# A change to a kernel

A Trainium2 kernel in raw Bass. Each change is traced through the code before it is run; then its result is given, and at the end why.

## The inputs

From the reference program:

~~~python
D_MODEL = 1024
BATCH = 1
SEQ = 512
DEPTH = 2
EPS = 1e-6
D_FF = 2816
GLA_HEADS = 4
GLA_DK = 128
GLA_DV = 256
GLA_GATE_RANK = 16
GLA_GATE_TAU = 16.0
GLA_CHUNK = 64
GLA_QK = GLA_HEADS * GLA_DK
GLA_V = GLA_HEADS * GLA_DV
SSD_HEADS = 16
SSD_HEADDIM = 64
SSD_STATE = 128
SSD_GROUPS = 2
SSD_CONV = 4
SSD_CHUNK = 128
SSD_INNER = SSD_HEADS * SSD_HEADDIM
SSD_BC = SSD_GROUPS * SSD_STATE
SSD_CONV_CH = SSD_INNER + 2 * SSD_BC
HY_IN_SIZES = (GLA_QK, GLA_QK, GLA_V, GLA_V, GLA_GATE_RANK, SSD_INNER, SSD_CONV_CH, SSD_HEADS)
HY_IN_WIDTH = 2 * GLA_QK + 2 * GLA_V + GLA_GATE_RANK + SSD_INNER + SSD_CONV_CH + SSD_HEADS
MIX_WIDTH = GLA_V + SSD_INNER
DSA_HEADS = 16
DSA_Q_RANK = 256
DSA_LATENT = 128
DSA_VDIM = 64
IDX_HEADS = 16
IDX_DIM = 64
TOPK_MAX = 256
Q_BLOCK = 128
REL_BUCKETS = 32
REL_MAX_DIST = 128
kernel_name = 'hybrid_gla_ssd_dsa_macaron'
~~~

The reference program's inputs, by name, type and shape:

~~~text
x: float32 [1, 512, 1024]
ffn_norm_g: float32 [2, 2, 1024]
ffn_w_gate: float32 [2, 2, 1024, 2816]
ffn_w_up: float32 [2, 2, 1024, 2816]
ffn_w_down: float32 [2, 2, 2816, 1024]
mix_norm_g: float32 [2, 1024]
hy_w_in: float32 [1, 1024, 5664]
gla_w_gate2: float32 [1, 16, 512]
gla_b_gate: float32 [1, 512]
gla_norm_g: float32 [1, 1024]
ssd_conv_w: float32 [1, 4, 1536]
ssd_conv_b: float32 [1, 1536]
ssd_dt_bias: float32 [1, 16]
ssd_a_log: float32 [1, 16]
ssd_d: float32 [1, 16]
ssd_norm_g: float32 [1, 1024]
hy_w_out: float32 [1, 2048, 1024]
dsa_w_dq: float32 [1, 1024, 256]
dsa_q_norm_g: float32 [1, 256]
dsa_w_uq: float32 [1, 256, 2048]
dsa_w_dkv: float32 [1, 1024, 128]
dsa_kv_norm_g: float32 [1, 128]
dsa_w_uv: float32 [1, 16, 128, 64]
dsa_w_o: float32 [1, 1024, 1024]
idx_w_q: float32 [1, 256, 1024]
idx_w_k: float32 [1, 1024, 64]
idx_ln_g: float32 [1, 64]
idx_ln_b: float32 [1, 64]
idx_w_w: float32 [1, 1024, 16]
rel_bias: float32 [32, 16]
final_norm_g: float32 [1024]
~~~

## The kernel

This version passes the check below. Parts that the changes do not touch are left out, as marked.

~~~python
from contextlib import ExitStack
import concourse.bass as bass
from concourse import mybir
F32 = mybir.dt.float32
F32R = mybir.dt.float32r
I32 = mybir.dt.int32
I8 = mybir.dt.int8
ALU = mybir.AluOpType
ACT = mybir.ActivationFunctionType
KB = 1024
P = 128
TOK = 512
D = 1024
KT = D // P
TT = TOK // P
# ... lines 16 to 18 left out
GH, GDK, GDV, GRANK, GTAU = 4, 128, 256, 16, 16.0
GVT = GH * GDV // P
SH, SHD, SN, SG, TAPS = 16, 64, 128, 2, 4
SI = SH * SHD
XT = (SI + 2 * SG * SN) // P
# ... lines 24 to 26 left out
HY_Z = HY_G + GRANK
HY_XBC = HY_Z + SI
# ... lines 29 to 31 left out
AH, AL, AV, AQR = 16, 128, 64, 256
# ... lines 33 to 35 left out
LAG, RING = 4, 8
SKEW = 16
EARLY = TT * AH - 8
MASKED, TAKEN = -1e30, -3e38
SLOTS = 4
# ... lines 41 to 43 left out
def build_program(nc, a, out):
    ctx = ExitStack()
    with ctx:
        def sb(name, shape, dt=F32):
            return ctx.enter_context(nc.sbuf_tensor(name, shape, dt))
        def sem(name):
            return ctx.enter_context(nc.semaphore(name))
        x = sb("x", [P, KT, TOK])
        H0 = nc.sbuf_base
        h_hi = sb("h_hi", [P, KT, TOK], F32R)
        h_lo = sb("h_lo", [P, KT, TOK], F32R)
# ... lines 55 to 57 left out
        ident = sb("ident", [P, P])
        ones = sb("ones", [P, P])
        sq = sb("sq", [P, 4, TOK])
        rs = sb("rs", [P, 4, 16])
        rms_rows = sb("rms_rows", [P, TOK])
        gains = sb("gains", [P, 176])
        pcols = sb("pcols", [P, 16])
        ps = ctx.enter_context(nc.psum_tensor("ps", [P, 8, 512], F32))
# ... lines 66 to 68 left out
        def at(name, shape, kb, dt=F32):
            return nc.alloc_sbuf_tensor_at(name, shape, dt, offset=A0 + int(kb * KB))
# ... lines 71 to 92 left out
        tri = at("tri", [P, P], 99)
# ... lines 94 to 97 left out
        xbc = at("xbc", [P, XT, TOK], 0)
        z_gate_tiles = at("z_gate_tiles", [P, SI // P, TOK], 24)
        acum_rows = at("acum_rows", [P, 2, SH, P], 40)
# ... lines 101 to 109 stand in the diff
        ysq = at("ysq", [P, KT, TOK], 80)
        rgrp = at("rgrp", [P, SG, TOK], 72)
        xgrp = at("xgrp", [P, SG, TOK], 76)
        toks = at("toks", [P, 2, TT, SH], 98)
        wtok = at("wtok", [P, 2, 2, SH], 98.5)
        acum_dram = nc.dram_tensor("acum_scratch", (SH, TOK), F32).ap()
        bias_rows = at("bias_rows", [P, AH, TOK], 64)
        att_q = at("att_q", [P, AH, TOK], 0)
# ... lines 118 to 137 left out
        stat = at("stat", [P, 4, 8], 99.5)
# ... lines 139 to 145 left out
        NU = {"ffn": 2 * FT + 3 * KT, "mix0": 1 + 8 + 2 * GVT + KT + SI // P + XT + KT, "mix1": 18}
        NX = {"ffn": 3 * KT, "mix0": 2 * KT, "mix1": KT}
        UB, XB, un, xn = {}, {}, 0, KT
# ... lines 149 to 153 left out
        OPS, NORMS, XNORM = {}, {}, {}
# ... lines 155 to 175 left out
        Z_BANKS = (1, 6, 7)
        def SPREAD_BANK(st):
            return 7 if st.startswith("ffn") else 3
        GAIN = {st: KT * int(st[3]) if st.startswith("ffn") else 32 + KT * int(st[3]) for st in STAGES}
# ... lines 180 to 189 left out
        hi_ready, lo_ready, unit_used = sem("hi_ready"), sem("lo_ready"), sem("unit_used")
        consts_ready, iota_ready, mask_steps = sem("consts_ready"), sem("iota_ready"), sem("mask_steps")
        par_landed, cols_landed = sem("par_landed"), sem("cols_landed")
        x_landed = [sem("x_landed_low"), sem("x_landed_high")]
        ffn_gain_landed, ffn_gain_turned = sem("ffn_gain_landed"), sem("ffn_gain_turned")
# ... lines 195 to 201 stand in the diff
        r_silu, z_silu = sem("r_silu"), sem("z_silu")
        wg2_landed = sem("wg2_landed")
        silu_done, mul_done, ahi_done, alo_done = sem("silu_done"), sem("mul_done"), sem("ahi_done"), sem("alo_done")
        sq_ready, sq_added, ss_done = sem("sq_ready"), sem("sq_added"), sem("ss_done")
        rsq_steps, rstd_ready, bc_done = sem("rsq_steps"), sem("rstd_ready"), sem("bc_done")
        omul_done, ohi_done, opnd_ready = sem("omul_done"), sem("ohi_done"), sem("opnd_ready")
# ... lines 208 to 216 left out
        s_dt, s_dta, s_acum, s_scr, s_tok, s_tokev = (sem(n) for n in ("s_dt", "s_dta", "s_acum", "s_scr", "s_tok", "s_tokev"))
        s_acb = [sem("s_acb_even"), sem("s_acb_odd")]
# ... lines 219 to 225 stand in the diff
        d_raw, d_kx, d_cen, d_kc, d_sq, d_ss, d_rs, d_bc = (sem("d_" + n) for n in ("raw", "index_k_raw", "cen", "index_k_centred", "sq", "ss", "rs", "bc"))
        d_mul, d_hi, d_ql, d_kv, d_kn, d_dup, d_tr, d_trev = (sem("d_" + n) for n in ("mul", "hi", "ql", "kv", "index_k", "dup", "tr", "trev"))
        d_tile, d_ix, d_relu, d_acc = sem("d_tile"), sem("d_ix"), sem("d_relu"), sem("d_acc")
        a_log, a_max, a_exp, a_rec, a_nrm, a_tr, a_pt, a_pv, a_o = (sem("a_" + n) for n in (
            "log", "max", "exp", "rec", "nrm", "tr", "probs_T", "pv", "o"))
# ... lines 231 to 236 stand in the diff
        GB_B, GB_N, GB_CB, GB_SN, GB_Q, GB_KV, GB_F, GB_CW = 48, 52, 60, 72, 80, 82, 83, 128
        block = ctx.enter_context(nc.Block())
        @block.sync
        def _(sp):
            def load(n, i, srcs):
                if n >= SLOTS or not isinstance(i, int):
                    sp.wait_ge(lo_ready, n - SLOTS + 1 + 4 * i)
                for dst, src in srcs:
                    sp.dma_start(dst, src).then_inc(raw_landed[n % SLOTS], 16)
# ... lines 246 to 249 left out
            def columns(n, w, c0, tiles, kt=KT):
                with sp.Fori(0, tiles // 4) as i:
                    for j in range(4):
                        load(n + j, i, [(slot(n + j, kt), w[:, :, bass.ds(i * (4 * P) + (c0 + j * P), P)])])
                return n + tiles
# ... lines 255 to 284 left out
            for st in STAGES:
                n = UB[st]
                if st.startswith("ffn"):
                    q = int(st[3])
                    g_src, u_src, d_src = (kp(w[q // 2, q % 2]) for w in (wg, wu, wd))
                    for f0, nf in PHASES:
# ... lines 291 to 301 left out
                        n = columns(n + 2 * nf, d_src[:, f0:f0 + nf, :], 0, KT, nf)
                elif st == "mix0":
                    w = kp(w_in)
                    s0 = slot(n)
                    load(n, 0, [(s0[:, :, 0:32], w[:, :, HY_G:HY_G + 32]),
                                (s0[:, :, 32:64], w[:, :, HY_G:HY_G + 32]),
                                (s0[:, :, DT0:DT0 + SH], w[:, :, HY_DT:HY_DT + SH]),
                                (s0[:, :, DT0 + SH:P], w[:, :, HY_Z:HY_Z + P - DT0 - SH])])
                    n = columns(n + 1, w, HY_Q, 8)
                    for j in range(8):
                        k, c0 = 2 * (j % 4), HY_V + 512 * (j // 4)
                        load(n + j, 0, [(slot(n + j, 2, 512), w[:, k:k + 2, c0:c0 + 512])])
# ... lines 314 to 320 stand in the diff
                    dkv, iw, ww = kp(a["dsa_w_dkv"][0]), kp(a["idx_w_k"][0]), kp(a["idx_w_w"][0])
                    for j in range(2):
# ... lines 323 to 330 left out
                    n = columns(n + 10, kp(a["dsa_w_o"][0]), 0, KT)
# ... lines 332 to 337 left out
        def _(pool):
            pool.memset(ones[:, :], 1.0).then_inc(consts_ready, 1)
            pool.memset(ident[:, :], 0.0).then_inc(consts_ready, 1)
# ... lines 341 to 346 left out
            pool.wait_ge(x_upd, 2 * KT)
            pool.dma_start(line_dram, line[:, :].rearrange("h (o c) -> h o c", o=1).to_broadcast([AH, SKEW, LINE])).then_inc(l_scr, 16)
            if "mix0" in STAGES:
                pool.wait_ge(x_upd, XB["mix0"])
# ... lines 351 to 354 left out
                pool.dma_start(acum_dram, dt_tmp[DT0:DT0 + SH, 2, :]).then_inc(s_scr, 16)
                pool.wait_ge(s_scr, 16)
# ... lines 357 to 363 stand in the diff
            if "mix1" in STAGES:
                pool.wait_ge(x_upd, XB["ffn1"] if "mix0" in STAGES else KT)
                pool.wait_ge(l_scr, 16)
                for j, p0 in enumerate(range(0, P, SKEW)):
                    pool.wait_ge(unit_used, UB["ffn1"] + 7 * (j + 1))
                    lines = bass.AP(tensor=line_dram.tensor, offset=P - 1 - p0, ap=[[LINE - 1, SKEW], [SKEW * LINE, AH], [1, TOK]])
# ... lines 370 to 377 left out
                for r in range(TT * AH):
                    w = P * (r // AH + 1)
                    pool.wait_ge(a_rec, r + 1)
                    q = r % RING
                    pool.tensor_scalar(probs[:, q, 0:w], probs[:, q, 0:w], stat[:, 2, q:q + 1], 1.0,
                                       ALU.mult, ALU.mult).then_inc(a_nrm, 1)
        @block.scalar
        def _(act):
            def produce_hi(n, i=0):
                if n >= NUNITS:
                    return
                s = n % SLOTS
                act.wait_ge(raw_landed[s], LAND[n] + 16 * i)
                if n >= SLOTS:
                    act.wait_ge(unit_used, n - SLOTS + 1 + 4 * i)
                act.activation(w_hi[:, s, :], w_raw[:, s, :], ACT.Copy).then_inc(hi_ready, 1)
            def next_x(st, xc, m):
                act.wait_ge(x_upd, xc + m + 1)
                if st in GAIN:
                    act.activation(h_hi[:, m, :], x[:, m, :], ACT.Copy,
                                   scale=gains[:, GAIN[st] + m:GAIN[st] + m + 1]).then_inc(ohi_done, 1)
# ... lines 399 to 450 left out
            def mix0(nxt):
# ... lines 452 to 475 left out
                for s in range(8):
                    if s % 4 == 3:
                        for i, c in enumerate(V_ORDER):
# ... lines 479 to 482 left out
                            act.activation(gla_v[:, c, 512 * (s // 4):512 * (s // 4) + 512], ps[:, 4 + c, :], ACT.Copy,
                                           scale=rs[:, 1, c:c + 1]).then_inc(v_half_out, 1)
# ... lines 485 to 489 left out
                act.activation(gla_chunk_decay[:, :, :], gla_sums[:, :, :].rearrange("p h (c t) -> p h c t", t=P)[:, :, :, P - 1], ACT.Exp,
                               scale=1.0 / GTAU).then_inc(g_dec, 1)
# ... lines 492 to 499 left out
                act.activation(dt_tmp[R, 0, :], dt_tmp[R, 0, :], ACT.Exp, scale=-1.0).then_inc(s_dt, 1)
                act.wait_ge(s_dt, 2)
                act.activation(dt_tmp[R, 0, :], dt_tmp[R, 0, :], ACT.Ln, bias=1.0).then_inc(s_dt, 1)
                act.activation(pcols[R, 10:11], pcols[R, 9:10], ACT.Exp).then_inc(s_dt, 1)
                for c in range(TT):
                    act.wait_ge(g_o, c + 1)
                    for b in range(2):
                        act.activation(gla_vT[:, 4 * b:4 * b + 4, c * P:(c + 1) * P],
                                       ps[:, 2 + b, :].rearrange("p (m t) -> p m t", m=4), ACT.Copy).then_inc(g_oev, 1)
# ... lines 509 to 516 left out
                n0 = UB["mix0"] + 25
                for m in range(KT):
                    act.wait_ge(h_normed, m + 1)
# ... lines 520 to 528 stand in the diff
                    act.activation(ssd_attn[:, c % 2, :, :], ssd_attn[:, c % 2, :, :], ACT.Exp).then_inc(s_pexp, 1)
                    act.wait_ge(s_wd, c + 1)
                    act.activation(wt[:, 0, :], wt[:, 0, :], ACT.Exp).then_inc(s_w, 1)
                    act.activation(wt[:, 1, :], acum_chunk[:, :, P - 1], ACT.Exp).then_inc(s_ea, 1)
                    act.wait_ge(s_ea, 2 * c + 1)
                    act.activation(acum_chunk, acum_chunk, ACT.Exp).then_inc(s_ea, 1)
                zu = n0 + XT
                def z_gate(m):
# ... lines 537 to 566 stand in the diff
                    act.activation(ysq[:, m, :], xbc[:, m, :], ACT.Square).then_inc(sq_ready, 1)
                n0 = UB["mix0"] + NU["mix0"] - KT
                for m in range(KT):
                    produce_hi(n0 + m + SLOTS)
                    if m == 0:
                        act.wait_ge(bc_done, NORMS["ssd"] + 1)
                        act.activation(rgrp[:, :, :], ps[:, 0:SG, :], ACT.Copy).then_inc(grp_ready, 1)
                    if m:
                        next_x(nxt, XB["mix0"] + KT, m - 1)
                next_x(nxt, XB["mix0"] + KT, KT - 1)
            def mix1(nxt):
# ... lines 578 to 580 left out
                for t in range(1, 4):
                    act.wait_ge(tile_out, 4 + T1 + t)
                    act.activation(sq[:, t - 1, :], q_latent_raw[:, t - 1, :] if t < 3 else kv_raw[:, :], ACT.Square).then_inc(d_raw, 1)
# ... lines 584 to 592 left out
                def q_out(t):
# ... lines 594 to 597 left out
                    dst = index_q[:, t, :] if t < KT else att_q[:, t - KT, :]
                    act.activation(dst, ps[:, 4 + (T1 + t) % 4, :], ACT.Copy,
                                   scale=1.0 if t < KT else float(AL) ** -0.5).then_inc(tile_out, 1)
# ... lines 601 to 613 left out
                NR = TT * AH
# ... lines 615 to 623 left out
                def values_out(k):
                    b, half = k // 2, k % 2
# ... lines 626 to 652 left out
                n0 = n + NU["mix1"] - KT
# ... lines 654 to 685 left out
        def _(dve):
            def produce_lo(n, i=0):
                if n >= NUNITS:
                    return
                s = n % SLOTS
                dve.wait_ge(hi_ready, n + 1 + 4 * i)
                dve.tensor_tensor(w_lo[:, s, :], w_raw[:, s, :], w_hi[:, s, :].bitcast(F32),
                                  ALU.subtract).then_inc(lo_ready, 1)
# ... lines 694 to 708 left out
            def rsqrt(z, c, scale, bank=2, stride=1):
# ... lines 710 to 713 left out
                sums = ps[:, bank, 0:(c - 1) * stride + 1:stride] if z else rs[:, 3, 0:c]
# ... lines 715 to 774 left out
            def add_x(xc, n, i, j, scale, bank=None):
                dve.wait_ge(unit_used, n + 1 + j + 4 * i)
                dve.wait_ge(x_upd, xc)
                xt = x[:, bass.ds(4 * i + j, 1), :] if not isinstance(i, int) else x[:, 4 * i + j:4 * i + j + 1, :]
# ... lines 779 to 821 left out
            def mix0(nxt):
# ... lines 823 to 966 left out
                n0 = n + 25
# ... lines 968 to 986 left out
                hg = SH // SG
                def by_head(t):
                    return t.rearrange("p (h d) -> p h d", h=SH)
                def over_width(w):
                    return w.rearrange("p (h o) -> p h o", o=1).to_broadcast([P, SH, SHD])
                def gaps(c):
                    dve.wait_ge(s_acb[c % 2], 16 * (c // 2 + 1))
                    acum_chunk = acum_rows[:, c % 2, :, :]
                    for h in range(SH):
                        ins = dve.tensor_scalar(ssd_attn[:, c % 2, h, :], acum_chunk[:, h, :], acum_tok[:, c, h:h + 1], 0.0, ALU.subtract, ALU.min)
                    ins.then_inc(s_D, 1)
                    dve.tensor_tensor(wtok[:, c % 2, 0, :], acum_chunk[:, :, P - 1], acum_tok[:, c, :], ALU.subtract).then_inc(s_wd, 1)
                def from_start(c):
                    dve.wait_ge(s_ea, 2 * c + 2)
# ... lines 1001 to 1088 stand in the diff
                gated_low(KT - 1)
                produce_lo(n0 + 2 * TT - 2 + SLOTS)
                dve.wait_ge(sq_ready, KT * (NORMS["ssd"] + 1))
                for w in (2, 1):
                    if w == 1:
                        dve.wait_ge(sq_tree, SG)
                    for g in range(SG):
                        lo = ysq[:, 4 * g:4 * g + w, :]
                        dve.tensor_tensor(lo, lo, ysq[:, 4 * g + w:4 * g + 2 * w, :], ALU.add).then_inc(sq_tree, 1)
                produce_lo(n0 + 2 * TT - 1 + SLOTS)
                rsqrt(NORMS["ssd"], SG * TT, 1.0 / (SI // SG), 1)
                last_updates(XB["mix0"] + KT, n + NU["mix0"] - KT, 1.0, nxt, add_groups)
            def mix1(nxt):
                n = UB["mix1"]
                dve.wait_ge(a_cneg, 2)
                dve.tensor_copy(identr[:, :], ident[:, :]).then_inc(a_const, 1)
                dve.tensor_scalar(cmat[:, :], ident[0:IDIM, 0:IDIM], 1.0 / IDIM, None, ALU.subtract).then_inc(a_const, 1)
# ... lines 1106 to 1166 left out
                for r in range((TT - 1) * IH):
# ... lines 1168 to 1171 left out
                    if h == 0:
                        dve.tensor_scalar(index_scores[:, b, 0:w], sq[:, r % 4, 0:w], wcol, None, ALU.mult).then_inc(d_acc, 1)
                    else:
                        dve.wait_ge(d_acc, r)
                        dve.scalar_tensor_tensor(out=index_scores[:, b, 0:w], in0=sq[:, r % 4, 0:w], scalar=wcol, in1=index_scores[:, b, 0:w],
                                                 op0=ALU.mult, op1=ALU.add).then_inc(d_acc, 1)
                    if b and h == 0:
                        add_causal(b - 1)
                    if b == 1:
# ... lines 1181 to 1188 stand in the diff
                for r in range(NR + 1):
                    b, h = r // AH, r % AH
                    w = P * (b + 1)
                    if r < NR:
                        dve.wait_ge(a_log, r + 1)
                        if r >= RING:
                            dve.wait_ge(a_tr, r - RING + 1)
                        dve.tensor_tensor_reduce(probs[:, r % RING, 0:w], ps[:, r % 2, 0:w], bias_rows[:, h, TOK - w:TOK], -1.0, 3e38,
                                                 ALU.add, ALU.min, stat[:, 0, r % RING:r % RING + 1]).then_inc(a_max, 1)
# ... lines 1198 to 1210 stand in the diff
                        dve.tensor_tensor(o_lo[:, d, c], att_out[:, d, c], o_hi[:, d, c].bitcast(F32), ALU.subtract).then_inc(e_lo, 1)
                dve.wait_ge(e_lo, KT)
                for d in range(KT):
                    c = slice(TOK - P, TOK)
                    dve.wait_ge(ohi_done, OPS["dsa"] + d + 1)
                    dve.tensor_tensor(o_lo[:, d, c], att_out[:, d, c], o_hi[:, d, c].bitcast(F32), ALU.subtract).then_inc(opnd_ready, 1)
                last_updates(XB["mix1"], n + NU["mix1"] - KT, 1.0, nxt)
# ... lines 1218 to 1226 left out
            def mstep(ins):
                ms[0] += 1
                ins.then_inc(mask_steps, 1)
# ... lines 1230 to 1270 left out
        def _(pe):
            def unit(n, bank, rh, rl, nk, i=0, ready=None):
                s = n % SLOTS
                pe.wait_ge(lo_ready, n + 1 + 4 * i)
                for k in range(nk):
                    if ready:
                        ready(k)
                    wh, wl = w_hi[:, s, k * P:(k + 1) * P], w_lo[:, s, k * P:(k + 1) * P]
                    pe.matmul(ps[:, bank, :], wh, rh[:, k, :], start=k == 0, stop=False)
                    pe.matmul(ps[:, bank, :], wh, rl[:, k, :], start=False, stop=False)
                    mm = pe.matmul(ps[:, bank, :], wl, rh[:, k, :], start=False, stop=k == nk - 1)
                mm.then_inc(unit_used, 1)
            def first_units(n, banks, st):
                o = OPS[st]
                def blocks(u, ks):
                    s = (n + u) % SLOTS
                    if ks[0] == 0:
                        pe.wait_ge(lo_ready, n + u + 1)
                    for k in ks:
                        if u == 0:
                            pe.wait_ge(opnd_ready, o + k + 1)
                        wh, wl = w_hi[:, s, k * P:(k + 1) * P], w_lo[:, s, k * P:(k + 1) * P]
                        dst = ps[:, banks[u], :]
                        pe.matmul(dst, wh, h_hi[:, k, :], start=k == 0, stop=False)
                        pe.matmul(dst, wh, h_lo[:, k, :], start=False, stop=False)
                        mm = pe.matmul(dst, wl, h_hi[:, k, :], start=False, stop=k == KT - 1)
                        if k == KT - 1:
                            mm.then_inc(unit_used, 1)
# ... lines 1299 to 1350 left out
            def sums(src, c0, bank=2):
                for t in range(TT):
                    mm = pe.matmul(ps[:, bank, c0 + t:c0 + t + P], src[:, t * P:(t + 1) * P], ones[:, :], start=True, stop=True, skip_group_check=True)
                return mm
            def sumsq_x(st):
                bank = SUM_BANK(st)
# ... lines 1357 to 1360 left out
            def spread(z, banks):
                pe.wait_ge(rstd_ready, z + 1)
                for b, bank in enumerate(banks):
                    for t in range(TT):
                        c = b * TT + t
                        mm = pe.matmul(ps[:, bank, t * P:(t + 1) * P], rs[:, 1, c:c + 1].to_broadcast([P, P]), ident[:, :],
                                       start=True, stop=True, skip_group_check=True)
                mm.then_inc(bc_done, 1)
# ... lines 1369 to 1419 left out
            def mix0(nxt):
# ... lines 1421 to 1443 left out
                def v_unit(s):
# ... lines 1445 to 1447 left out
                    for i, c in enumerate(V_ORDER):
# ... lines 1449 to 1452 left out
                        cc = slice(c * P, (c + 1) * P)
# ... lines 1454 to 1483 left out
                for c in range(TT):
# ... lines 1485 to 1490 left out
                    for m in range(GVT):
                        h, vt = m // 2, m % 2
                        dst = ps[:, 2 + m // 4, (m % 4) * P:(m % 4 + 1) * P]
# ... lines 1494 to 1515 left out
                def blocks(u, bank, ks, rh, rl):
                    if ks[0] == 0:
                        pe.wait_ge(lo_ready, u + 1)
                    for k in ks:
                        wh, wl = w_hi[:, u % SLOTS, k * P:(k + 1) * P], w_lo[:, u % SLOTS, k * P:(k + 1) * P]
                        pe.matmul(ps[:, bank, :], wh, rh[:, k, :], start=k == 0, stop=False)
                        pe.matmul(ps[:, bank, :], wh, rl[:, k, :], start=False, stop=False)
                        mm = pe.matmul(ps[:, bank, :], wl, rh[:, k, :], start=False, stop=k == KT - 1)
                        if k == KT - 1:
                            mm.then_inc(unit_used, 1)
# ... lines 1526 to 1528 left out
                spread(z, [0, 1, 2, 3])
                blocks(n + 24, 4, range(4, KT), h_hi, h_lo)
                n0 = n + 25
                for k in range(KT):
                    pe.wait_ge(opnd_ready, OPS["gla"] + k + 1)
                    for m in range(2):
                        blocks(n0 + m, O_BANK(m), [k], o_hi, o_lo)
                for m in range(2, KT):
                    if m == 3:
                        pe.wait_ge(tile_out, 4 + R0 + GVT)
                    if m >= 4:
# ... lines 1540 to 1619 stand in the diff
                    for t in range(TT):
                        for j in tiles:
                            mm = pe.matmul(ps[:, bank, c0 + t:c0 + t + P], sq[0:rows, j, t * P:(t + 1) * P], ones[0:rows, :],
                                           start=j == tiles[0], stop=j == tiles[-1], skip_group_check=True)
                    return mm
                def latent_spread(bank, c0):
                    for t in range(TT):
                        mm = pe.matmul(ps[:, bank, t * P:(t + 1) * P], rs[:, 1, c0 + t:c0 + t + 1].to_broadcast([P, P]), ident[:, :],
                                       start=True, stop=True, skip_group_check=True)
                    return mm
                for t in range(4):
                    pe.wait_ge(x_upd, XB["mix1"] - 3 + (T1 + t) % 4)
# ... lines 1632 to 1657 left out
                def q_tile(t):
# ... lines 1659 to 1663 left out
                    dst = ps[:, 4 + (T1 + t) % 4, :]
# ... lines 1665 to 1694 left out
                NR = TT * AH
# ... lines 1696 to 1738 left out
                n0 = n + NU["mix1"] - KT
# ... lines 1740 to 1816 left out
~~~

## The check

Each version is built for the chip and then run in the instruction-level simulator with its race detector on. The run must end, and the outputs must be finite and agree with the reference within bounds. A version can fail by a data race, a semaphore race, a deadlock, NaN or inf, wrong values, a read of memory that it has not written, or a refusal by the build. The simulator fills memory that was never written with NaN and refuses most reads of bytes that still belong to an earlier tile.

## Change 1, to the kernel above

~~~diff
--- before.py
+++ after.py
@@ -101,9 +101,9 @@
         ssd_attn = at("ssd_attn", [P, 2, SH, P], 56)
         xdt = at("xdt", [P, SI], 72)
         xdtw = at("xdtw", [P, SI], 76)
-        ssd_B = at("ssd_B", [P, SG, P], 80)
-        ssd_CB = at("ssd_CB", [P, SG, P], 81)
-        ssd_state = at("ssd_state", [P, SI], 82)
+        ssd_CB = at("ssd_CB", [P, TT, SG, P], 86)
+        ssd_B = at("ssd_B", [P, TT - 1, SG, P], 90)
+        ssd_state = at("ssd_state", [P, SI], 94)
         y_hi = at("y_hi", [P, KT, TOK], 40, F32R)
         y_lo = at("y_lo", [P, KT, TOK], 56, F32R)
         osq = at("osq", [P, GH, 2, TOK], 0)
@@ -195,7 +195,6 @@
         xt_done, par_done, gains_ready = sem("xt_done"), sem("par_done"), sem("gains_ready")
         x_upd = sem("x_upd")
         s_tap0, e_hi, e_lo = sem("s_tap0"), sem("e_hi"), sem("e_lo")
-        y_gated = sem("y_gated")
         sq_paired, sq_tree = sem("sq_paired"), sem("sq_tree")
         rb_ready, gate_scaled, up_scaled = sem("rb_ready"), sem("gate_scaled"), sem("up_scaled")
         grp_ready, grp_steps = sem("grp_ready"), sem("grp_steps")
@@ -219,7 +218,7 @@
         s_conv, s_conved, s_silu = sem("s_conv"), sem("s_conved"), sem("s_silu")
         h_summed, h_normed, h_normed_hi, h_normed_lo = sem("h_summed"), sem("h_normed"), sem("h_normed_hi"), sem("h_normed_lo")
         s_ea, s_pexp, s_wd, s_w, s_D, s_P, s_C = (sem(n) for n in ("s_ea", "s_pexp", "s_wd", "s_w", "s_D", "s_P", "s_C"))
-        s_cbm, s_tr, s_trB, s_Bev, s_xdt, s_xdtw = (sem(n) for n in ("s_cbm", "s_tr", "s_trB", "s_Bev", "s_xdt", "s_xdtw"))
+        s_cb, s_cbm, s_tr, s_trB, s_Bev, s_xdt, s_xdtw = (sem(n) for n in ("s_cb", "s_cbm", "s_tr", "s_trB", "s_Bev", "s_xdt", "s_xdtw"))
         s_y, s_yev, s_st, s_S1, s_S2, s_gate = (sem(n) for n in ("s_y", "s_yev", "s_st", "s_S1", "s_S2", "s_gate"))
         l_landed, l_mm, l_ev, l_scr, t_landed = (sem(n) for n in ("l_landed", "l_mm", "l_ev", "l_scr", "t_landed"))
         uv_landed, a_cneg, a_const = sem("uv_landed"), sem("a_cneg"), sem("a_const")
@@ -231,6 +230,7 @@
         v_mm, v_kept = sem("v_mm"), sem("v_kept")
         k_top, k_mask, k_causal = sem("k_top"), sem("k_mask"), sem("k_causal")
         R0, X0, V_ORDER = 9, 17, (1, 2, 3, 0)
+        CONV = (8, 9, 10, 11) + tuple(range(8))
         T1 = X0 if "mix0" in STAGES else 0
         wg, wu, wd = a["ffn_w_gate"], a["ffn_w_up"], a["ffn_w_down"]
         w_in, w_out = a["hy_w_in"][0], a["hy_w_out"][0]
@@ -314,7 +314,8 @@
                     n = columns(n + 8, w, HY_R, GVT)
                     wo = kp(w_out)
                     n = columns(n, wo[:, 0:KT, :], 0, KT)
-                    n = columns(n, w, HY_XBC, XT)
+                    n = columns(n, w, HY_XBC + SI, 2 * SG)
+                    n = columns(n, w, HY_XBC, SI // P)
                     n = columns(n, w, HY_Z, SI // P)
                     n = columns(n, wo[:, KT:2 * KT, :], 0, KT)
                 else:
@@ -357,7 +358,7 @@
                 pool.wait_ge(x_upd, XB["mix0"] + KT)
                 for c in range(TT):
                     if c >= 2:
-                        pool.wait_ge(s_y, c - 1)
+                        pool.wait_ge(s_y, SG * (c - 1))
                     pool.dma_start(acum_rows[:, c % 2, :, :],
                                    acum_dram[:, c * P:(c + 1) * P].rearrange("(o h) t -> o h t", o=1).to_broadcast([P, SH, P])
                                    ).then_inc(s_acb[c % 2], 16)
@@ -520,9 +521,9 @@
                     act.activation(h_hi[:, m, :], sq[:, m % 4, :], ACT.Copy).then_inc(h_normed_hi, 1)
                     produce_hi(n0 + m + SLOTS)
                 n0 += KT
-                def conv_silu(m):
-                    act.wait_ge(s_conved, m + 1)
-                    act.activation(xbc[:, m, :], sq[:, m % 2, :], ACT.Silu).then_inc(s_silu, 1)
+                def conv_silu(j):
+                    act.wait_ge(s_conved, j + 1)
+                    act.activation(xbc[:, CONV[j], :], sq[:, j % 2, :], ACT.Silu).then_inc(s_silu, 1)
                 def decays(c):
                     acum_chunk, wt = acum_rows[:, c % 2, :, :], wtok[:, c % 2, :, :]
                     act.wait_ge(s_D, c + 1)
@@ -537,30 +538,34 @@
                     act.wait_ge(unit_used, zu + m + 1)
                     act.activation(z_gate_tiles[:, m, :], ps[:, Z_BANKS[m % 3], :], ACT.Silu).then_inc(z_silu, 1)
                 last_tap = GB_CW + XT * (TAPS - 1)
-                for m in range(XT):
-                    produce_hi(n0 + m + SLOTS)
-                    if m >= 2:
-                        act.wait_ge(s_silu, m - 1)
-                    act.wait_ge(unit_used, n0 + m + 1)
-                    act.activation(sq[:, m % 2, :], ps[:, 4 + (X0 + m) % 4, :], ACT.Identity, scale=gains[:, last_tap + m:last_tap + m + 1],
+                for j in range(XT):
+                    m = CONV[j]
+                    produce_hi(n0 + j + SLOTS)
+                    if j >= 2:
+                        act.wait_ge(s_silu, j - 1)
+                    act.wait_ge(unit_used, n0 + j + 1)
+                    act.activation(sq[:, j % 2, :], ps[:, 4 + (X0 + j) % 4, :], ACT.Identity, scale=gains[:, last_tap + m:last_tap + m + 1],
                                    bias=gains[:, GB_CB + m:GB_CB + m + 1]).then_inc(s_tap0, 1)
-                    if m:
-                        conv_silu(m - 1)
-                    if m == 8:
-                        decays(0)
+                    if j:
+                        conv_silu(j - 1)
+                    if j in (3, 5):
+                        decays((j - 3) // 2)
+                    if j == 7:
+                        act.wait_ge(s_trB, 1)
+                        act.activation(ssd_B[:, 0:2, :, :], ps[:, 3, :].rearrange("p (c g n) -> p c g n", c=2, g=SG), ACT.Copy).then_inc(s_Bev, 1)
+                        act.activation(ssd_B[:, 2, :, :], ps[:, 1, 0:SG * P].rearrange("p (g n) -> p g n", g=SG), ACT.Copy).then_inc(s_Bev, 1)
                 n0 += XT
                 conv_silu(XT - 1)
                 produce_hi(n0 + SLOTS)
                 z_gate(0)
                 for c in range(TT):
-                    if c < TT - 1:
-                        decays(c + 1)
-                    produce_hi(n0 + 2 * c + 1 + SLOTS)
-                    if c < TT - 1:
-                        produce_hi(n0 + 2 * c + 2 + SLOTS)
                     if c:
                         z_gate(2 * c)
+                        produce_hi(n0 + 2 * c + SLOTS)
                     z_gate(2 * c + 1)
+                    produce_hi(n0 + 2 * c + 1 + SLOTS)
+                    if c < TT - 2:
+                        decays(c + 2)
                 for m in range(KT):
                     act.wait_ge(s_gate, m + 1)
                     act.activation(y_hi[:, m, :], xbc[:, m, :], ACT.Copy, scale=gains[:, GB_SN + m:GB_SN + m + 1]).then_inc(ohi_done, 1)
@@ -1001,88 +1006,98 @@
                     for g in range(SG):
                         ce = acum_rows[:, c % 2, g * hg:(g + 1) * hg, :]
                         dve.tensor_tensor(ce, ce, xbc[:, 10 + g:11 + g, c * P:(c + 1) * P].to_broadcast([P, hg, P]), ALU.mult).then_inc(s_C, 1)
-                def taps(m):
-                    cv = sq[:, m % 2, :]
-                    dve.wait_ge(s_tap0, m + 1)
+                def taps(j):
+                    m, cv = CONV[j], sq[:, j % 2, :]
+                    dve.wait_ge(s_tap0, j + 1)
                     for back in range(1, TAPS):
                         k = TAPS - 1 - back
                         if back > 1:
-                            dve.wait_ge(s_conv, (TAPS - 2) * m + back - 1)
-                        dve.scalar_tensor_tensor(out=cv[:, back:TOK], in0=ps[:, 4 + (X0 + m) % 4, 0:TOK - back],
+                            dve.wait_ge(s_conv, (TAPS - 2) * j + back - 1)
+                        dve.scalar_tensor_tensor(out=cv[:, back:TOK], in0=ps[:, 4 + (X0 + j) % 4, 0:TOK - back],
                                                  scalar=gains[:, GB_CW + XT * k + m:GB_CW + XT * k + m + 1],
                                                  in1=cv[:, back:TOK], op0=ALU.mult, op1=ALU.add).then_inc(s_conv if k else s_conved, 1)
-                for m in range(XT):
-                    if m:
-                        taps(m - 1)
-                    produce_lo(n0 + m + SLOTS)
-                    if m == 6:
-                        gaps(0)
+                def products(c):
+                    dve.wait_ge(s_pexp, c + 1)
+                    dve.wait_ge(s_cbm, 2)
+                    for g in range(SG):
+                        pmc = ssd_attn[:, c % 2, g * hg:(g + 1) * hg, :]
+                        dve.tensor_tensor(pmc, pmc, ssd_CB[:, c, g:g + 1, :].to_broadcast([P, hg, P]), ALU.mult).then_inc(s_P, 1)
+                def outputs(c):
+                    for g in range(SG):
+                        dve.wait_ge(s_y, SG * c + g + 1)
+                        for m in range(4 * g, 4 * g + 4):
+                            xt = xbc[:, m, c * P:(c + 1) * P]
+                            ins = dve.scalar_tensor_tensor(out=xt, in0=xt, scalar=pcols[:, m:m + 1], in1=ps[:, 4 + g, (m % 4) * P:(m % 4 + 1) * P],
+                                                           op0=ALU.mult, op1=ALU.add)
+                        ins.then_inc(s_yev, 1)
+                for j in range(XT):
+                    if j:
+                        taps(j - 1)
+                    produce_lo(n0 + j + SLOTS)
+                    if j in (1, 3):
+                        gaps(j // 2)
+                    if j == 6:
+                        for b in range(2):
+                            dve.wait_ge(s_cb, b + 1)
+                            dve.tensor_tensor(ssd_CB[:, 2 * b:2 * b + 2, :, :].rearrange("p c g t -> p (c g) t"),
+                                              ps[:, 2 * b, :].rearrange("p (n t) -> p n t", t=P),
+                                              tri[:, :].rearrange("p (o t) -> p o t", o=1).to_broadcast([P, 2 * SG, P]), ALU.mult).then_inc(s_cbm, 1)
+                    if j in (7, 9):
+                        products((j - 7) // 2)
+                    if j in (8, 10):
+                        dve.wait_ge(s_silu, 2 * SG)
+                        from_start((j - 8) // 2)
                 taps(XT - 1)
                 n0 += XT
                 produce_lo(n0 + SLOTS)
-                dve.wait_ge(s_silu, XT)
-                from_start(0)
                 for c in range(TT):
-                    wt, pmc = wtok[:, c % 2, :, :], ssd_attn[:, c % 2, :, :]
-                    dve.wait_ge(s_trB, c + 1)
-                    dve.tensor_tensor(ssd_CB[:, :, :], ps[:, 0, 0:SG * P].rearrange("p (g t) -> p g t", g=SG),
-                                      tri[:, :].rearrange("p (o t) -> p o t", o=1).to_broadcast([P, SG, P]), ALU.mult).then_inc(s_cbm, 1)
-                    if c < TT - 1:
-                        dve.tensor_copy(ssd_B[:, :, :], ps[:, 0, SG * P:2 * SG * P].rearrange("p (g n) -> p g n", g=SG)).then_inc(s_Bev, 1)
+                    wt = wtok[:, c % 2, :, :]
                     dve.wait_ge(s_tr, c + 1)
                     dve.tensor_tensor(by_head(xdt[:, :]), ps[:, 2:4, :].rearrange("p b (h d) -> p (b h) d", d=SHD),
                                       over_width(dt_tok[:, c, :]), ALU.mult).then_inc(s_xdt, 1)
-                    dve.wait_ge(s_w, c + 1)
-                    dve.wait_ge(s_xdt, c + 1)
                     if c < TT - 1:
+                        dve.wait_ge(s_w, c + 1)
+                        dve.wait_ge(s_xdt, c + 1)
                         dve.tensor_tensor(by_head(xdtw[:, :]), by_head(xdt[:, :]), over_width(wt[:, 0, :]), ALU.mult).then_inc(s_xdtw, 1)
-                    dve.wait_ge(s_pexp, c + 1)
-                    dve.wait_ge(s_cbm, c + 1)
-                    for g in range(SG):
-                        dve.tensor_tensor(pmc[:, g * hg:(g + 1) * hg, :], pmc[:, g * hg:(g + 1) * hg, :],
-                                          ssd_CB[:, g:g + 1, :].to_broadcast([P, hg, P]), ALU.mult).then_inc(s_P, 1)
-                    if c < TT - 1:
-                        gaps(c + 1)
-                    if 0 < c < TT - 1:
-                        produce_lo(n0 + 2 * c + SLOTS)
-                    if c == TT - 1:
-                        dve.wait_ge(s_yev, c)
-                        for m in range(SI // P):
-                            dve.wait_ge(z_silu, m + 1)
-                            ins = dve.tensor_tensor(xbc[:, m, 0:c * P], xbc[:, m, 0:c * P], z_gate_tiles[:, m, 0:c * P], ALU.mult)
-                        ins.then_inc(y_gated, 1)
-                    dve.wait_ge(s_y, c + 1)
-                    if c < TT - 1:
-                        if c:
-                            dve.tensor_tensor(by_head(ssd_state[:, :]), by_head(ssd_state[:, :]), over_width(wt[:, 1, :]), ALU.mult).then_inc(s_S1, 1)
-                        dve.wait_ge(s_st, c + 1)
-                        new = ps[:, 2:4, :].rearrange("p b t -> p (b t)")
-                        if c:
-                            dve.wait_ge(s_S1, c)
-                            dve.tensor_tensor(ssd_state[:, :], ssd_state[:, :], new, ALU.add).then_inc(s_S2, 1)
-                        else:
-                            dve.tensor_copy(ssd_state[:, :], new).then_inc(s_S2, 1)
-                        from_start(c + 1)
                     if c == TT - 1:
                         break
-                    for m in range(SI // P):
-                        xt = xbc[:, m, c * P:(c + 1) * P]
-                        ins = dve.scalar_tensor_tensor(out=xt, in0=xt, scalar=pcols[:, m:m + 1],
-                                                       in1=ps[:, 4 + m // 4, (m % 4) * P:(m % 4 + 1) * P],
-                                                       op0=ALU.mult, op1=ALU.add)
-                    ins.then_inc(s_yev, 1)
-                    produce_lo(n0 + 2 * c + 1 + SLOTS)
+                    if c:
+                        products(c + 1)
+                        dve.wait_ge(s_y, SG * (c + 1))
+                        dve.tensor_tensor(by_head(ssd_state[:, :]), by_head(ssd_state[:, :]), over_width(wt[:, 1, :]), ALU.mult).then_inc(s_S1, 1)
+                        produce_lo(n0 + 2 * c + SLOTS)
+                    else:
+                        produce_lo(n0 + 2 * c + 1 + SLOTS)
+                    dve.wait_ge(s_st, c + 1)
+                    new = ps[:, 2:4, :].rearrange("p b t -> p (b t)")
+                    if c:
+                        dve.wait_ge(s_S1, c)
+                        dve.tensor_tensor(ssd_state[:, :], ssd_state[:, :], new, ALU.add).then_inc(s_S2, 1)
+                        from_start(c + 1)
+                        produce_lo(n0 + 2 * c + 1 + SLOTS)
+                    else:
+                        dve.tensor_copy(ssd_state[:, :], new).then_inc(s_S2, 1)
+                    outputs(c)
+                    if c < TT - 2:
+                        gaps(c + 2)
+                def early_gate(m):
+                    dve.wait_ge(s_yev, SG * (TT - 1))
+                    dve.wait_ge(z_silu, m + 1)
+                    xt = xbc[:, m, 0:(TT - 1) * P]
+                    dve.tensor_tensor(xt, xt, z_gate_tiles[:, m, 0:(TT - 1) * P], ALU.mult)
                 def gated_low(m):
                     dve.wait_ge(ohi_done, OPS["ssd"] + m + 1)
                     dve.scalar_tensor_tensor(out=y_lo[:, m, :], in0=xbc[:, m, :], scalar=gains[:, GB_SN + m:GB_SN + m + 1],
                                              in1=y_hi[:, m, :].bitcast(F32), op0=ALU.mult, op1=ALU.subtract).then_inc(opnd_ready, 1)
-                dve.wait_ge(y_gated, 1)
+                for m in range(SI // P):
+                    early_gate(m)
                 last = slice((TT - 1) * P, TOK)
                 for m in range(SI // P):
                     xt = xbc[:, m, last]
+                    dve.wait_ge(s_y, SG * (TT - 1) + m // 4 + 1)
                     dve.scalar_tensor_tensor(out=xt, in0=xt, scalar=pcols[:, m:m + 1], in1=ps[:, 4 + m // 4, (m % 4) * P:(m % 4 + 1) * P],
                                              op0=ALU.mult, op1=ALU.add).then_inc(s_yev, 1)
-                    dve.wait_ge(s_yev, TT + m)
+                    dve.wait_ge(s_yev, SG * (TT - 1) + m + 1)
                     dve.tensor_tensor(xt, xt, z_gate_tiles[:, m, last], ALU.mult).then_inc(s_gate, 1)
                     if m:
                         gated_low(m - 1)
@@ -1181,8 +1196,6 @@
                         select(0, h)
                     if b == 2 and h % 2:
                         select(1, h // 2)
-                    if r % 12 == 10:
-                        produce_lo(n + 6 + r // 12 + SLOTS)
                 add_causal(TT - 2)
                 dve.wait_ge(t_landed, 16 * (P // SKEW))
                 NR = TT * AH
@@ -1198,13 +1211,15 @@
                         if r < 3 * ROUNDS and r % 2 == 0:
                             i = ROUNDS // 2 + r // 2
                             select(1 + i // ROUNDS, i % ROUNDS)
-                    if 1 <= r <= NR:
-                        q = r - 1
+                    k = 1 if r > NR - 4 else 2 if r and r % 2 == 0 else 0
+                    if k:
                         dve.wait_ge(a_exp, r)
-                        if q >= RING:
-                            dve.wait_ge(a_nrm, q - RING + 1)
-                        q = q % RING
-                        dve.reciprocal(stat[:, 2, q:q + 1], stat[:, 1, q:q + 1]).then_inc(a_rec, 1)
+                        if r > RING:
+                            dve.wait_ge(a_nrm, r - RING)
+                        q = (r - k) % RING
+                        dve.reciprocal(stat[:, 2, q:q + k], stat[:, 1, q:q + k]).then_inc(a_rec, k)
+                    if 3 * AH < r < EARLY and r % 2:
+                        produce_lo(n + 10 + (r - 3 * AH) // 2)
                     if EARLY + 1 <= r:
                         d, c = r - EARLY - 1, slice(0, TOK - P)
                         dve.wait_ge(e_hi, d + 1)
@@ -1540,80 +1555,101 @@
                         pe.wait_ge(x_upd, XB["mix0"] + m - 3)
                     unit(n0 + m, O_BANK(m), o_hi, o_lo, KT)
                 n0 += KT
-                for m in range(XT):
-                    if m < 4:
-                        pe.wait_ge(x_upd, XB["mix0"] + KT - 3 + (X0 + m + 3) % 4)
+                for j in range(XT):
+                    if j < 4:
+                        pe.wait_ge(x_upd, XB["mix0"] + KT - 3 + (X0 + j + 3) % 4)
                         pe.wait_ge(h_normed_lo, KT)
                     else:
-                        pe.wait_ge(s_conved, m - 3)
-                    unit(n0 + m, 4 + (X0 + m) % 4, h_hi, h_lo, KT)
+                        pe.wait_ge(s_conved, j - 3)
+                    unit(n0 + j, 4 + (X0 + j) % 4, h_hi, h_lo, KT)
+                    if j == 5:
+                        pe.wait_ge(s_silu, 2 * SG)
+                        for b in range(2):
+                            for c in (2 * b, 2 * b + 1):
+                                cc = slice(c * P, (c + 1) * P)
+                                for g in range(SG):
+                                    k = (c % 2) * SG + g
+                                    mm = pe.matmul(ps[:, 2 * b, k * P:(k + 1) * P], xbc[:, 8 + g, cc], xbc[:, 10 + g, cc],
+                                                   start=True, stop=True, skip_group_check=True)
+                            mm.then_inc(s_cb, 1)
+                        for c in range(TT - 1):
+                            for g in range(SG):
+                                k = (c % 2) * SG + g
+                                mm = pe.transpose(ps[:, (3, 3, 1)[c], k * P:(k + 1) * P], xbc[:, 8 + g, c * P:(c + 1) * P], ident[:, :])
+                        mm.then_inc(s_trB, 1)
                 n0 += XT
-                def z_unit(m):
-                    if m >= 3:
-                        pe.wait_ge(z_silu, m - 2)
-                    unit(n0 + m, Z_BANKS[m % 3], h_hi, h_lo, KT)
-                z_unit(0)
+                def z_part(m, ks):
+                    u, bank = n0 + m, Z_BANKS[m % 3]
+                    if ks[0] == 0:
+                        if m >= 3:
+                            pe.wait_ge(z_silu, m - 2)
+                        else:
+                            pe.wait_ge(s_Bev, 2)
+                    blocks(u, bank, ks, h_hi, h_lo)
+                z_part(0, range(0, KT))
                 pe.wait_ge(s_silu, XT)
                 for c in range(TT):
                     if c:
-                        pe.wait_ge(s_cbm, c)
-                        pe.wait_ge(s_Bev, c)
                         pe.wait_ge(s_S2, c)
+                    else:
+                        pe.wait_ge(s_cbm, 2)
                     cc = slice(c * P, (c + 1) * P)
-                    for g in range(SG):
-                        mm = pe.matmul(ps[:, 0, g * P:(g + 1) * P], xbc[:, 8 + g, cc], xbc[:, 10 + g, cc], start=True, stop=True, skip_group_check=True)
-                    for g in range(SG):
-                        mm = pe.transpose(ps[:, 0, (SG + g) * P:(SG + g + 1) * P], xbc[:, 8 + g, cc], ident[:, :])
-                    mm.then_inc(s_trB, 1)
                     for m in range(SI // P):
                         mm = pe.transpose(ps[:, 2 + m // 4, (m % 4) * P:(m % 4 + 1) * P], xbc[:, m, cc], ident[:, :])
                     mm.then_inc(s_tr, 1)
-                    z_unit(2 * c + 1)
-                    if c < TT - 1:
-                        pe.wait_ge(s_Bev, c + 1)
-                        pe.wait_ge(s_xdtw, c + 1)
-                        for g in range(SG):
-                            mm = pe.matmul(ps[:, 2 + g, :], ssd_B[:, g, :], xdtw[:, g * 512:(g + 1) * 512], start=True, stop=True)
-                        mm.then_inc(s_st, 1)
-                    pe.wait_ge(s_P, 2 * (c + 1))
-                    pe.wait_ge(s_C, 2 * (c + 1))
-                    if c:
-                        pe.wait_ge(s_yev, c)
-                    else:
-                        pe.wait_ge(s_conved, XT)
-                    for h in range(SH):
-                        m = h // 2
-                        dst = ps[(h % 2) * SHD:(h % 2 + 1) * SHD, 4 + m // 4, (m % 4) * P:(m % 4 + 1) * P]
+                    z_part(2 * c + 1, range(0, 4 if c < TT - 1 else KT))
+                    pe.wait_ge(s_xdt, c + 1)
+                    for g in range(SG):
+                        pe.wait_ge(s_P, SG * c + g + 1)
+                        pe.wait_ge(s_C, SG * c + g + 1)
                         if c:
-                            pe.matmul(dst, ssd_state[:, h * SHD:(h + 1) * SHD], acum_rows[:, c % 2, h, :], start=True, stop=False, skip_group_check=True)
-                        mm = pe.matmul(dst, xdt[:, h * SHD:(h + 1) * SHD], ssd_attn[:, c % 2, h, :], start=c == 0, stop=True, skip_group_check=True)
-                    mm.then_inc(s_y, 1)
-                    if c < TT - 1:
-                        z_unit(2 * c + 2)
+                            pe.wait_ge(s_yev, SG * (c - 1) + g + 1)
+                        else:
+                            pe.wait_ge(s_conved, XT)
+                        for h in range(8 * g, 8 * g + 8):
+                            m = h // 2
+                            dst = ps[(h % 2) * SHD:(h % 2 + 1) * SHD, 4 + g, (m % 4) * P:(m % 4 + 1) * P]
+                            if c:
+                                pe.matmul(dst, ssd_state[:, h * SHD:(h + 1) * SHD], acum_rows[:, c % 2, h, :], start=True, stop=False, skip_group_check=True)
+                            mm = pe.matmul(dst, xdt[:, h * SHD:(h + 1) * SHD], ssd_attn[:, c % 2, h, :], start=c == 0, stop=True, skip_group_check=True)
+                        mm.then_inc(s_y, 1)
+                    if c == TT - 1:
+                        break
+                    z_part(2 * c + 1, range(4, KT))
+                    pe.wait_ge(s_xdtw, c + 1)
+                    for g in range(SG):
+                        mm = pe.matmul(ps[:, 2 + g, :], ssd_B[:, c, g, :], xdtw[:, g * 512:(g + 1) * 512], start=True, stop=True)
+                    mm.then_inc(s_st, 1)
+                    z_part(2 * c + 2, range(0, KT))
                 z = NORMS["ssd"]
                 n0 = n + NU["mix0"] - KT
                 half = KT // SG
-                for m in range(KT):
+                def group_blocks(m, ks):
                     u, bank = n0 + m, GROUP_BANKS[m % 3]
-                    if m >= 3:
-                        pe.wait_ge(x_upd, XB["mix0"] + KT + m - 2)
-                    pe.wait_ge(lo_ready, u + 1)
-                    for k in range(KT):
-                        if m == 0:
-                            pe.wait_ge(opnd_ready, OPS["ssd"] + k + 1)
+                    if ks[0] == 0:
+                        pe.wait_ge(lo_ready, u + 1)
+                    for k in ks:
                         dst, st, en = ps[:, bank + k // half, :], k % half == 0, k % half == half - 1
                         wh, wl = w_hi[:, u % SLOTS, k * P:(k + 1) * P], w_lo[:, u % SLOTS, k * P:(k + 1) * P]
                         pe.matmul(dst, wh, y_hi[:, k, :], start=st, stop=False)
                         pe.matmul(dst, wh, y_lo[:, k, :], start=False, stop=False)
                         mm = pe.matmul(dst, wl, y_hi[:, k, :], start=False, stop=en)
-                        if m == 2 and k == half - 1:
-                            spread(z, [0, 1])
-                    mm.then_inc(unit_used, 1)
-                    if m == 1:
-                        pe.wait_ge(sq_tree, 2 * SG)
-                        for g in range(SG):
-                            mm = sums(ysq[:, 4 * g, :], g * TT, 1)
-                        mm.then_inc(ss_done, 1)
+                        if k == KT - 1:
+                            mm.then_inc(unit_used, 1)
+                for k in range(KT):
+                    pe.wait_ge(opnd_ready, OPS["ssd"] + k + 1)
+                    for m in range(2):
+                        group_blocks(m, [k])
+                group_blocks(2, range(0, 4))
+                pe.wait_ge(sq_tree, 2 * SG)
+                for g in range(SG):
+                    mm = sums(ysq[:, 4 * g, :], g * TT, 1)
+                mm.then_inc(ss_done, 1)
+                group_blocks(2, range(4, KT))
+                spread(z, [0, 1])
+                for m in range(3, KT):
+                    pe.wait_ge(grp_steps, 3 * (m - 3) + 2)
+                    group_blocks(m, range(KT))
             def mix1(nxt):
                 n = UB["mix1"]
                 def latent_sums(rows, tiles, bank, c0):
~~~

### Trace

1. The hunks, in order.
- Layout: ssd_CB becomes [P,4,2,P] at 86, ssd_B [P,3,2,P] at 90, ssd_state moves to 94.
- y_gated is dropped, s_cb is added, and CONV orders the conv tiles 8..11 then 0..7.
- sync loads the XBC columns in that order.
- pool waits `s_y, SG * (c - 1)`.
- ACT: conv by j, decays earlier, B evacuated at j 7, z gates reordered.
- DVE: CB masking, products and from_start move into the conv loop; outputs go by group; early_gate is new.
- mix1: four produce_lo calls move, and reciprocals are paired with `then_inc(a_rec, k)`.
- PE: CB and B^T after conv unit 5 in banks 0, 2, 3, 1; z units split; y by group; out-projection units 0 and 1 interleaved; grp_steps replaces x_upd.

2. Layout in KB. xbc 0-24, z 24-40, acum_rows 40-56, ssd_attn 56-72, xdt 72-76, xdtw 76-80, CB 86-90, B 90-93, state 94-98, toks 98-98.5. These are disjoint. ysq 80-96 overlaps CB, B and state. Does ACT write ysq too early? ysq[3] (86-88) covers CB of chunks 0 and 1. ysq[4] (88-90) covers chunks 2 and 3 and follows s_gate 5, which needs `s_y` 8, hence s_P 8. ysq[7] (94-96) also follows s_y 8, after the last state read. Closed. Earlier tenants of 86-98 are in omitted lines.

3. y_hi over acum_rows. Chunk 3 is in slot 1, 48-56. y_hi[0..3] is 40-48 and may be written at s_y 7, while PE still reads group 1 in slot 1; no overlap. y_hi[4..7] follows s_y 8. y_lo over ssd_attn has the same shape. Closed by `dve.wait_ge(s_y, SG * (TT - 1) + m // 4 + 1)`.

4. Weights. Units 0..3 of XBC come from HY_XBC+SI, units 4..11 from HY_XBC. `m = CONV[j]` picks the gains and the xbc tile, while bank and sq slot go by j in ACT, DVE and PE alike. j=0 gives bank 5, tile 8; j=5 bank 6, tile 1; j=11 bank 4, tile 7. Consistent.

5. Conv waits. PE after unit 5 waits s_silu 4. conv_silu(3) runs in ACT j=4, which needs unit 4 and taps(3) at DVE j=4; neither needs anything later from PE. decays(0) at ACT j=3 needs gaps(0) at DVE j=1, which needs the pool DMA after x_upd XB+KT. PE unit 3 waits x_upd XB+KT-3+(17+3+3)%4 = XB+KT, so that update is due by then; its DVE lines are omitted but precede this loop. decays(1) at j=5 needs gaps(1) at j=3. No cycle.

6. PSUM in that phase. CB chunks 0,1 go to bank 0 and 2,3 to bank 2; B chunks 0,1 to bank 3, chunk 2 to bank 1 columns 0..255. ACT copies match those shapes. Bank 1 is reused by z 0 after `s_Bev` 2; bank 2 by chunk transposes after `s_cbm` 2. Banks 0..3 were freed before unit 3 by h_normed_lo KT and x_upd XB+KT. Z bank 6 (m=1) held conv j=9; PE waits s_silu 12 first. y banks 4 and 5 wait s_conved 12. Closed.

7. New operands. CB masking has one PSUM input, one SBUF input, both [P,4,P]. products broadcasts [P,1,P] to [P,8,P], all SBUF. outputs reads xbc and one PSUM tile. All start at partition 0 on VectorE; legal.

8. Chunk loop, c=0. DVE: s_tr 1, xdt, xdtw, then produce_lo(N0+5), which needs ACT's hi after z_gate(1), which needs PE's z1 second half after y(0). y(0) needs xdt 1, s_P 2, s_C 2, all earlier. Then s_st 1, state, outputs(0), gaps(2). gaps(2) waits s_acb[0] 32; pool issues it at s_y 2. Chunk 0 reads of slot 0 are finished by then through s_C 2.

9. c=1: products(2) needs s_pexp 3 from decays(2), at the end of ACT c=0, fed by gaps(2). s_y 4 needs s_S2 1, s_P 4, s_C 4. from_start(2) needs s_ea 6. c=2: products(3) needs decays(3) at ACT c=1, fed by gaps(3) at DVE c=1. No cycle. Overwriting xdt at c=1 follows outputs(0) with s_y 2; overwriting xdtw follows s_st. State scaling follows s_y SG*(c+1).

10. Unit counts. DVE makes N0+4, then +5, +6, +7, +8, +9, then +10 and +11 after the gating. ACT gives the same order. PE needs N0+8 and N0+9 before its interleaved k=0; both come at c=2. Unit N0+10 comes after gated_low(7), and PE needs it only then. Closed.

11. y_gated removed. early_gate increments nothing. Its columns 0..383 are published by the later s_gate increments on the same DVE queue. The Trainium skill's VectorE page warns that the pipeline drain does not make a same-engine read-after-write safe; gated_low reads them after `wait_ge(ohi_done, ...)`, which follows s_gate. Its own reads follow s_yev 6. Fine.

12. Interleaved group_blocks. Unit 1 now starts at opnd_ready +1, when DVE has issued gating only to about m=1 and still reads banks 4 and 5 up to m=7. Does GROUP_BANKS[1] name 4? The definition is omitted. Unit 0 already started that early in the passing code, so entry 0 is not 4; entry 1 is undetermined. If it were 4, PE would overwrite unread y. Open.

13. grp_steps. PE m=3 waits 2, m=7 waits 14. The increments sit in omitted add_groups. Each such update needs only units already issued (update 4 for 14 at three steps each, update 6 at two), so no hang; whether step 2 ends both bank reads is unseen.

14. Tail. Sums go to bank 1 after s_gate-linked z reads; spread overwrites banks 0 and 1 after rstd_ready, when the sums have been read. Unit 2 is complete before the spread wait. Fine.

15. mix1 produce_lo. Old r=10,22,34,46 gave n+10..n+13. New r=49,51,53,55 gives n+10+(r-48)//2 = the same four. Their hi halves were already needed in the index phase.

16. Reciprocals. r=2..60 even gives 60, then r=61..64 gives 4: 64 in all. r=60 takes slots 2:4, r=61 slot 4. Reusing slots of heads r-10 and r-9 needs a_nrm r-8, as waited. At r=10, a_tr 3 needs head 2, done at r=4. exp of head h follows max h, issued after the reciprocal of h-8. The overview in the Trainium skill says compute semaphores step by 1, while this increments by 2; pool's `a_rec, r + 1` is still met correctly, and legality of 2 is not settled by that line.

17. Weighing. No printed line gives a certain fault. The riskiest new access is unit 1's write to GROUP_BANKS[1] beside the reads of banks 4 and 5, then the early release by grp_steps; neither can be settled from the printed lines. Among printed lines the riskiest is ysq/y_hi over live chunk 3 data, closed by the s_y wait of step 3. The forecast is a pass, with a bank race as the main alternative.

Verdict before the run: it passes the check (chance of passing: 74 in 100).

### Result

The version passed the check. It also gave the right result on a Trainium2 chip.

## Why change 1 passed

A near version failed with a data race:

~~~text
RaceCondition: Single-core race (core 0)
WRITE(ysq_85) without proper synchronization with prior op READ(ssd_state_81) which is PE instruction #3310, but this WRITE is only synchronized with PE instructions through #3309.
Prior Instruction I-10975 :  PE Matmult wait:S[s_yev]>=6 out=[dt.float32@ps_set+2560:[[4096, 64], [1, 128]]] in=[dt.float32@acum_rows_75_set+3072:[[4096, 128], [1, 128]], dt.float32@ssd_state_81_set+512:[[1024, 128], [1, 64]]] start_tensor_calc=True stop_tensor_calc=False tile_size=(128, 64) tile_position=(0, 0) 
[cut]
~~~

From that version to this one:

~~~diff
--- before.py
+++ after.py
@@ -104,5 +104,5 @@
         ssd_CB = at("ssd_CB", [P, TT, SG, P], 86)
         ssd_B = at("ssd_B", [P, TT - 1, SG, P], 90)
-        ssd_state = at("ssd_state", [P, SI], 82)
+        ssd_state = at("ssd_state", [P, SI], 94)
         y_hi = at("y_hi", [P, KT, TOK], 40, F32R)
         y_lo = at("y_lo", [P, KT, TOK], 56, F32R)
~~~

The place where this could most easily have broken is the end of the SSD part. The PE now signals `s_y` once per group, and the gating of tile m waits only for `SG * (TT - 1) + m // 4 + 1`, which is 7 for m = 0..3. ACT can therefore square tiles 0..3 into `ysq` while the PE still computes group 1 of chunk 3.

`ysq` starts at 80 KB with 2 KB per tile. The near version had `ssd_state` at 82, so heads 8..15 lay at 84-86, exactly `ysq[2]`, which may be written at `s_y` 7. The message names that pair. The PE matmult waits `s_yev>=6` (chunk 3, group 1), writes `ps+2560` (bank 5) and reads `ssd_state+512` (head 8).

`ssd_state = at("ssd_state", [P, SI], 94)` keeps it right. The state fills 94-98, only `ysq[7]` (94-96) meets it, and that write follows `s_gate` 8, hence `s_y` 8, after every state read. `ssd_CB` at 86-90 and `ssd_B` at 90-93 had their last use earlier.

In the kernel before the change, state at 82 was safe because `s_y` rose once per chunk, after all sixteen heads, and DVE waited for it before the last chunk's gating.

The rule, that a write over reused bytes must wait for the last read, is shown by the code and the message.

The trace in hindsight. The forecast was right. Step 2 decided it: `ysq[7]` is the only tile over the state, and it follows `s_y` 8. It did not try the old address 82, where `ysq[2]` would need only 7. Step 3 quoted the wait and applied the same test to `y_hi`. 

Steps 12 and 13 rested on the left-out `GROUP_BANKS` and `add_groups`, and parts of steps 5 and 6 on left-out lines. The pass and the right result on the chip show no fault from unit 1's early start or the `grp_steps` waits, but do not print those definitions. Step 16's doubt about a compute increment of 2 is also answered: build, simulator and chip took it, although the Trainium skill's overview says compute semaphores increment by 1.

To carry over. When a completion signal is split into finer parts and a later buffer reuses the bytes, compute for each tile of the new writer which part it waits for and which readers of those bytes that part leaves running.
